# A change to a kernel

A Trainium2 kernel in Tile for eight cores. Each change is traced through the code before it is run; then its result is given, and at the end why.

## The inputs

From the reference program:

~~~python
D_MODEL = 1024
BATCH = 1
SEQ = 1024
DEPTH = 1
N_M = 4
HD_M = 128
MW = N_M * HD_M
MLSTM_CHUNK = 128
CONV_W = 5
N_A = 4
HD_A = 64
AW = N_A * 2 * HD_A
D_MIX = MW + AW
Q_BLOCK = 128
REL_BUCKETS = 32
REL_MAX_DIST = 128
D_FF = 4 * D_MODEL
EPS = 1e-6
C_QK_M = 0
C_V_M = 2 * MW
C_O_M = 3 * MW
C_G = 4 * MW
C_Q_A = C_G + 4 * N_M
C_K_A = C_Q_A + AW
C_V_A = C_K_A + AW
D_IN = C_V_A + AW
kernel_name = 'hybrid_mlstm_diffattn_block'
_drawn_inputs = setup_float32
def setup_float32(seed: int = 0) -> dict:
    key = jax.random.key(0)
    ks = jax.random.split(key, 20)
    f32 = jnp.float32
    nrm = lambda k, s, sc: jax.random.normal(k, s, f32) * sc
    forget_base = jnp.array([0.0, 1.0, 0.0, 1.0], f32)[:, None] * jnp.linspace(3.0, 6.0, N_M, dtype=f32)[None, :]
    return {
        'x': nrm(ks[0], (BATCH, SEQ, D_MODEL), 1.0),
        'norm1_g': 1.0 + nrm(ks[1], (DEPTH, D_MODEL), 0.02),
        'w_in': nrm(ks[2], (DEPTH, D_MODEL, D_IN), D_MODEL ** -0.5),
        'conv_w': nrm(ks[3], (DEPTH, CONV_W, 2 * MW), CONV_W ** -0.5),
        'conv_b': nrm(ks[4], (DEPTH, 2 * MW), 0.01),
        'gate_b': forget_base[None] + nrm(ks[5], (DEPTH, 4, N_M), 0.1),
        'mlstm_norm_g': 1.0 + nrm(ks[6], (DEPTH, MW), 0.02),
        'q_norm_g': 1.0 + nrm(ks[7], (DEPTH, HD_A), 0.02),
        'k_norm_g': 1.0 + nrm(ks[8], (DEPTH, HD_A), 0.02),
        'lambdas': nrm(ks[9], (DEPTH, 4, HD_A), 0.1),
        'diff_norm_g': 1.0 + nrm(ks[10], (DEPTH, AW), 0.02),
        'rel_bias': nrm(ks[11], (REL_BUCKETS, N_A), 0.5),
        'w_out': nrm(ks[12], (DEPTH, D_MIX, D_MODEL), D_MIX ** -0.5),
        'norm2_g': 1.0 + nrm(ks[13], (DEPTH, D_MODEL), 0.02),
        'w_ff1': nrm(ks[14], (DEPTH, D_MODEL, D_FF), D_MODEL ** -0.5),
        'w_ff2': nrm(ks[15], (DEPTH, D_FF, D_MODEL), D_FF ** -0.5),
    }
def setup_float32(seed=0):
    import zlib
    import numpy as np
    out = dict(_drawn_inputs(seed))
    spreads = {}
    factors = {'conv_b': 8.0,
     'mlstm_norm_g': 7.942,
     'q_norm_g': 5.437,
     'k_norm_g': 5.831,
     'lambdas': 5.165,
     'diff_norm_g': 5.466,
     'norm2_g': 3.322}
    for name, (base, spread) in spreads.items():
        noise = np.random.default_rng([zlib.crc32(name.encode()), seed]).standard_normal(out[name].shape)
        drawn = base * np.exp(spread * noise) if base else spread * noise
        out[name] = __import__('jax').numpy.asarray(drawn.astype(out[name].dtype))
    for name, factor in factors.items():
        out[name] = (out[name] * factor).astype(out[name].dtype)
    return out
def setup_inputs():
    return {k: jnp.asarray(v).astype(jnp.bfloat16) for k, v in setup_float32(0).items()}
~~~

## The kernel

This version passes the check below. Parts that the changes do not touch are left out, as marked.

~~~python
import numpy as np
import ml_dtypes
import concourse.bass as bass
import concourse.tile as tile
from concourse import mybir
from concourse.libnrt import (
    PhysicalAddress,
    get_dma_mask_from_physical,
    logical_to_physical_core_id,
)
F32 = mybir.dt.float32
BF = mybir.dt.bfloat16
HF = mybir.dt.float16
I32 = mybir.dt.int32
ALU = mybir.AluOpType
ACT = mybir.ActivationFunctionType
AX = mybir.AxisListType
EPS = 1e-6
NEG = -1e30
C_O = 1536
C_G = 2048
C_QA = 2064
C_KA = 2576
C_VA = 3088
DBG = None
def input_shard_spec():
    head = ("core_a", "core_b")
    return {
        "gate_b": (None, None, head),
        "mlstm_norm_g": (None, head),
        "diff_norm_g": (None, head),
        "rel_bias": (None, head),
    }
def _bucket(rel):
    nb, me = 16, 8
    n = np.abs(rel)
    nf = np.maximum(n, 1).astype(np.float32)
    large = me + (
        np.log(nf / np.float32(me)) / np.float32(np.log(128 / me)) * np.float32(nb - me)
    ).astype(np.int32)
    large = np.minimum(large, nb - 1)
    return np.where(rel > 0, nb, 0) + np.where(n < me, n, large)
# ... lines 43 to 45 left out
    eye = np.eye(128, dtype=np.float32)
# ... lines 47 to 69 left out
def kernel(tc: tile.TileContext, ins: dict, outs: list) -> None:
    nc = tc.nc
    out = outs[0]
    PE, V, S, G, Q = nc.tensor, nc.vector, nc.scalar, nc.gpsimd, nc.sync
# ... lines 74 to 76 left out
    strips = nc.dram_tensor("strips", [1, 2048], BF, kind="Internal")
    flr_d = nc.dram_tensor("flr_d", [1, 1024], F32, kind="Internal")
# ... lines 79 to 85 left out
    sb = ctx.enter_context(tc.sbuf_pool(name="sb", bufs=1))
    rot = ctx.enter_context(tc.sbuf_pool(name="rot", bufs=4))
# ... lines 88 to 90 left out
    def pst(name="w"):
        return ps.tile([128, 512], F32, tag="w", name=name)
    gmine = sb.tile([128, 2], F32, name="gmine")
    gpeer = sb.tile([128, 2], F32, name="gpeer")
    kmine = sb.tile([128, 512], HF, name="kmine")
    kpeer = sb.tile([128, 512], HF, name="kpeer")
    cmine = sb.tile([128, 129], BF, name="cmine")
    cpeer = sb.tile([128, 129], BF, name="cpeer")
    va = sb.tile([128, 516], BF, name="va")
    vap = sb.tile([128, 516], BF, name="vap")
    rm = sb.tile([128, 4, 128], BF, name="rm")
    ra = sb.tile([128, 4, 128], BF, name="ra")
# ... lines 103 to 110 left out
    def arms():
        for arm in tc.SwitchCoreId([mybir.EngineType.Pool], n=256):
            rank = arm.logical % 8
            base = arm.logical - rank
            def target(r, arm=arm, base=base):
                phys = logical_to_physical_core_id(base + r, arm.node_id_4)
                pa = PhysicalAddress.from_phys(phys, node_id=arm.node_id_4)
                return pa, get_dma_mask_from_physical(arm.pa.phys, phys)
            yield rank, target
    def pair_send(sem, dst, src):
        for rank, target in arms():
            pa, mask = target(rank ^ 1)
            cc.remote_dma(
                dst[:], src[:], remote_sem=sem, pid=pa.pnc, routing_id=pa.rid, dma_engine_mask=mask
            )
    def arrived(sem, dst):
        cc.wait_inc(sem, 16, acquire=[dst[:]])
# ... lines 128 to 143 left out
    one = sb.tile([128, 2], F32, name="one")
    V.memset(one[:, 0:1], 1.0)
    mhalf = sb.tile([128, 8], F32, name="mhalf")
    V.memset(mhalf[:], -0.5)
    warm = sb.tile([128, 1], F32, name="warm")
    S.activation(warm[:], one[:, 0:1], ACT.Softplus)
    cmain = sb.tile([128, 704], BF, name="cmain")
    xr4 = sb.tile([128, 4, 1024], BF, tag="t8a", name="xr4")
    xr = [xr4[:, i, :] for i in range(4)]
    xh = sb.tile([2, 1024], BF, tag="t2a", name="xh")
# ... lines 154 to 156 left out
        Q.dma_start(out=xr[i], in_=xt[bass.ds(n, 1)].rearrange("a p d -> (a p) d"))
    S.dma_start(out=cmain[:], in_=t_main[bass.ds(half, 1)].rearrange("a p c -> (a p) c"))
    rg1 = sb.tile([8, 128], BF, name="rg1")
    S.dma_start(out=rg1[:], in_=ins["norm1_g"].rearrange("o (k p) -> (o k) p", p=128))
    S.dma_start(out=xh[:], in_=x[bass.ds(512 - half * 2, 2), :])
    rows = sb.tile([24, 128], BF, name="rows")
# ... lines 163 to 165 left out
    wg = sb.tile([128, 8, 16], BF, name="wg")
    Q.dma_start(out=wg[:], in_=w_in[:, C_G : C_G + 16].rearrange("(k p) c -> p k c", p=128))
    gbt = sb.tile([128, 4], BF, name="gbt")
    Q.dma_start(out=gbt[:], in_=ins["gate_b"][0].rearrange("g o -> o g").to_broadcast([128, 4]))
    h128 = head * 128
    def wslice(name, col):
        t = sb.tile([128, 8, 128], BF, tag={"wka": "t2b", "wkm": "t2c", "wqa": "t2d"}.get(name, name), name=name)
        Q.dma_start(out=t[:], in_=w_in[:, bass.ds(h128 + col, 128)].rearrange("(k p) c -> p k c", p=128))
        return t
    wka = wslice("wka", C_KA)
    rbt = sb.tile([32, 1], BF, name="rbt")
    Q.dma_start(out=rbt[:], in_=ins["rel_bias"][:, :])
    oh = sb.tile([32, 2176], BF, tag="t4a", name="oh")
    Q.dma_start(out=oh[:], in_=t_onehot[bass.ds(half, 1)].rearrange("a p c -> (a p) c"))
    Q.dma_start(out=rows[0:5, :], in_=cw[:, hc])
    Q.dma_start(out=rows[5:10, :], in_=cw[:, hc2])
    Q.dma_start(out=rows[14:22, :], in_=ins["norm2_g"].rearrange("o (k p) -> (o k) p", p=128))
    wqa = wslice("wqa", C_QA)
    G.dma_start(out=rows[10:11, :], in_=cb[:, hc])
    G.dma_start(out=rows[11:12, :], in_=cb[:, hc2])
    G.dma_start(out=rows[12:13, :], in_=ins["mlstm_norm_g"][:, :])
    G.dma_start(out=rows[13:14, :], in_=ins["diff_norm_g"][:, :])
# ... lines 188 to 190 left out
    wkm = wslice("wkm", 512)
    wvm = wslice("wvm", 1024)
    wqm = wslice("wqm", 0)
    wva = wslice("wva", C_VA)
    wog = wslice("wog", C_O)
    lvt = sb.tile([128, 4, 64], BF, name="lvt")
# ... lines 197 to 200 left out
    xres = sb.tile([128, 1024], BF, name="xres")
    nr = nc.s_assert_within((3 - head) + half * (head * 2 + 1), 0, 7)
    def wpiece(src, name, after=None):
        t = ring.tile([128, 4096], BF, tag="wff", name=name)
        if after is not None:
            G.tensor_copy(t[0:1, 0:1], after[0:1, 0:1])
        Q.dma_start(out=t[:].rearrange("p (k c) -> p k c", c=src.shape[1]), in_=src.rearrange("(k p) c -> p k c", p=128))
        return t[:].rearrange("p (k c) -> p k c", c=src.shape[1])
    wo, w1 = [], []
    def load_wo(n, after):
        wo.append(wpiece(ins["w_out"][0][n * 512 : n * 512 + 512, :], f"wo{n}", after))
    def load_w1(c, after):
        w1.append(wpiece(ins["w_ff1"][0][:, c * 512 : c * 512 + 512], f"w1_{c}", after))
    perm, eye = cmain[:, 0:128], cmain[:, 128:256]
    tri = [cmain[:, 256:384], cmain[:, 384:512]]
    flip, blk2 = cmain[:, 512:640], cmain[:, 640:642]
    rowmap = cmain[0:24, 642:666]
    junk = sb.tile([128, 1024], BF, name="junk")
    junk2 = sb.tile([128, 512], BF, tag="t1a", name="junk2")
    def rsqrt_g(dst, total, eps):
        G.tensor_scalar(dst, total, eps, None, ALU.add)
        G.tensor_tensor(dst, dst, mhalf[0 : dst.shape[0], 0 : dst.shape[1]], ALU.pow)
# ... lines 223 to 228 left out
    qaug = [sb.tile([128, 512], HF, name=f"qaug{m}") for m in range(2)]
    kaug = [sb.tile([128, 1024], HF, name=f"kaug{m}") for m in range(2)]
# ... lines 231 to 234 left out
    zer = sb.tile([128, 512], BF, name="zer")
    V.memset(zer[:], 0.0)
    lfp = sb.tile([128, 14], F32, name="lfp")
    V.memset(lfp[:, 0:6], 0.0)
    vm = sb.tile([128, 516], BF, name="vm")
# ... lines 240 to 244 left out
    ones = sb.tile([128, 128], F32, name="ones")
# ... lines 246 to 251 left out
    cpre = sb.tile([128, 128], F32, name="cpre")
    cneg = sb.tile([128, 128], F32, name="cneg")
    csel = sb.tile([2, 2, 128], F32, name="csel")
    eye2 = sb.tile([2, 2], F32, name="eye2")
    permf = sb.tile([128, 128], F32, name="permf")
    def keep_warm(n):
        wu = pacc.tile([128, 512], F32, tag="acc0", name="wu")
        for _ in range(n):
            PE.matmul(wu[:], lhsT=zer[:, 0:128], rhs=zer[:], start=True, stop=True)
    def bank(b, name):
        return pacc.tile([128, 512], F32, tag=f"acc{b}", name=name)
    def tl(i):
        return slice(i * 128, i * 128 + 128)
    keep_warm(8)
    gps = pst("gps")
    PE.matmul(gps[:, 0:8], lhsT=rg1[:], rhs=cmain[0:8, 128:136], start=True, stop=True)
    g1 = sb.tile([128, 8], F32, name="g1")
    ssq = sb.tile([128, 10], F32, name="ssq")
    rsth = sb.tile([2, 1], F32, name="rsth")
    hT = sb.tile([128, 8, 512], HF, tag="t8b", name="hT")
    hTh = sb.tile([128, 8, 2], HF, name="hTh")
    def x_squares(i):
        S.activation(junk[:, 0:512], xr[i][:, 0:512], ACT.Square, accum_out=ssq[:, 2 * i : 2 * i + 1])
        V.tensor_tensor_reduce(
            out=junk2[:], in0=xr[i][:, 512:1024], in1=xr[i][:, 512:1024], scale=1.0, scalar=0.0,
            op0=ALU.mult, op1=ALU.add, accum_out=ssq[:, 2 * i + 1 : 2 * i + 2],
        )
    def x_flip(i):
        tps = []
        for b in range(2):
            tp = pst("tp")
            for q in range(4):
                k = b * 4 + q
                PE.matmul(tp[:, tl(q)], lhsT=xr[i][:, tl(k)], rhs=perm, start=True, stop=True)
            tps.append(tp)
        return tps
    def x_out_v(i, tp, k, q, n):
        V.tensor_tensor(
            hT[:, k + q : k + q + n, tl(i)], tp[:, q * 128 : q * 128 + n * 128].rearrange("p (q c) -> p q c", c=128),
            g1[:, k + q : k + q + n].unsqueeze(2).to_broadcast([128, n, 128]), ALU.mult,
        )
    def x_out_s(i, tp, qs_):
        for q in qs_:
            S.activation(hT[:, 4 + q, tl(i)], tp[:, tl(q)], ACT.Copy, scale=g1[:, 4 + q : 5 + q])
# ... lines 296 to 308 left out
    sps_ = bank(2, "sps")
    PE.matmul(sps_[:, 0:8], lhsT=permf[:], rhs=ssq[:, 0:8], start=True, stop=True)
    msq = sb.tile([128, 4], F32, name="msq")
    r1 = sb.tile([128, 4], F32, name="r1")
    V.tensor_reduce(msq[:], sps_[:, 0:8].rearrange("p (i c) -> p i c", c=2), AX.X, ALU.add)
    V.tensor_scalar(msq[:], msq[:], 1.0 / 1024, EPS, ALU.mult, ALU.add)
    G.tensor_tensor(r1[:], msq[:], mhalf[:, 0:4], ALU.pow)
# ... lines 316 to 320 left out
    wgs = sb.tile([128, 8, 4], BF, name="wgs")
    gb4 = sb.tile([128, 4], F32, name="gb4")
    wg_f = wg[:].rearrange("p k (g h) -> p k g h", h=4)
    for d, base in ((0, hA), (1, hB)):
        V.tensor_copy(
            wgs[:, :, 2 * d : 2 * d + 2].unsqueeze(3), wg_f[:, :, bass.ds(base, 2), bass.ds(head, 1)]
        )
    for d, base in ((0, hA), (1, hB)):
        V.tensor_copy(gb4[:, 2 * d : 2 * d + 2], gbt[:, bass.ds(base, 2)])
    stp = sb.tile([1, 2048], BF, tag="t4b", name="stp")
    def strip(n):
        bp = pst("bp")
        PE.matmul(bp[0:1, :], lhsT=rbt[:], rhs=oh[:, n * 512 : n * 512 + 512], start=True, stop=True)
        return bp
# ... lines 335 to 338 left out
    PE.matmul(vps[:, 24:25], lhsT=oh[:, 2048:2176], rhs=rbt[:], start=True, stop=True)
    V.tensor_scalar(cpre[:], tri[0], 0.0, None, ALU.is_equal)
    V.tensor_scalar_mul(cneg[:], eye, -1.0)
    V.tensor_copy(csel[:], cmain[0:2, 128:130].unsqueeze(2).to_broadcast([2, 2, 128]))
    S.copy(stp[:, 1024:1536], bp2[0:1, :])
    V.tensor_copy(stp[:, 1536:2048], bp3[0:1, :])
    Q.dma_start(out=strips[:, 1024:2048], in_=stp[:, 1024:2048])
    vec = sb.tile([128, 25], F32, name="vec")
    gsc = sb.tile([128, 4], F32, name="gsc")
    far = vec[:, 24:25]
    gq, gk = vec[:, 22:23], gsc[:, 3:4]
    g2 = vec[:, 14:22]
    diag = sb.tile([128, 10, 128], BF, name="diag")
    def proj_part(pp, w, ks):
        for k in ks:
            PE.matmul(pp[:], lhsT=w[:, k, :], rhs=hT[:, k, :], start=(k == 0), stop=(k == 7))
    def row_part(pr, w, i):
        for k in range(8):
            PE.matmul(pr[:, tl(i)], lhsT=hT[:, k, tl(i)], rhs=w[:, k, :], start=(k == 0), stop=(k == 7))
    def qk_squares(pp):
        sq = rot.tile([128, 512], BF, tag="sq", bufs=2, name="sq")
        S.activation(sq[:], pp[:], ACT.Square)
        return sq
    def qk_sums(sq):
        sp = pst("sp")
        for i in range(4):
            PE.matmul(sp[:, 2 * i : 2 * i + 2], lhsT=sq[:, tl(i)], rhs=blk2, start=True, stop=True)
        return sp
    def qk_rstd(sp):
        sc = rot.tile([128, 8], F32, tag="sc", bufs=2, name="sc")
        V.tensor_tensor(
            sc[:].rearrange("p (i c) -> p i c", c=2), sp[:, 0:8].rearrange("p (i c) -> p i c", c=2),
            eps4[:].unsqueeze(2).to_broadcast([128, 4, 2]), ALU.add,
        )
        G.tensor_tensor(sc[:], sc[:], mhalf[:], ALU.pow)
        return sc
    def spread(src, n):
        rb = rot.tile([128, 512], HF, tag="rb", bufs=2, name="rb")
        V.tensor_copy(rb[:].rearrange("p (a c) -> p a c", a=n), src[:].unsqueeze(2).to_broadcast([128, n, 512 // n]))
        return rb
    def across(rb):
        rp = pst("rp")
        for i in range(4):
            PE.matmul(rp[:, tl(i)], lhsT=rb[:, tl(i)], rhs=eye, start=True, stop=True)
        rr = rot.tile([128, 512], HF, tag="rr", bufs=2, name="rr")
        S.copy(rr[:], rp[:])
        return rr
    pcs = [sb.tile([128, 516], BF, name=f"pc{n}") for n in range(2)]
    for pc in pcs:
        G.memset(pc[:, 514:516], 0.0)
    def conv_halo(w):
        ph = pst("ph")
        for k in range(8):
            PE.matmul(ph[:, 0:2], lhsT=w[:, k, :], rhs=hTh[:, k, :], start=(k == 0), stop=(k == 7))
        return ph
    def conv_scale(pc, pp, ph):
        V.tensor_tensor(pc[:, 2:514], pp[:], rx[:], ALU.mult)
        V.tensor_copy(pc[:, 0:2], ph[:, 0:2])
    def conv_out(pc, which):
        cp = pst("cp")
        PE.matmul(
            cp[:], lhsT=rows[:, :], rhs=cmain[0:24, 652 + which : 653 + which].to_broadcast([24, 512]),
            start=True, stop=False,
        )
        for j in range(5):
            PE.matmul(cp[:], lhsT=diag[:, which * 5 + j, :], rhs=pc[:, j : j + 512], start=False, stop=(j == 4))
        th = rot.tile([128, 512], BF, tag="th", bufs=2, name="th")
        S.activation(th[:], cp[:], ACT.Tanh, scale=0.5)
        return cp, th
    def silu(cp, th, dst):
        V.scalar_tensor_tensor(dst[:], th[:], 1.0, cp[:], ALU.add, ALU.mult)
    def scale_rows(dst, pr):
        for i in range(4):
            S.activation(dst[:, i, 0:128], pr[:, tl(i)], ACT.Copy, scale=r1[:, i : i + 1])
# ... lines 413 to 418 left out
    gts = sb.tile([128, 4, 4], F32, name="gts")
# ... lines 420 to 425 left out
    S.activation(l1, fg, ACT.Softplus, scale=-1.0)
    S.activation(warm[:], lfp[:, 6:7], ACT.Exp, scale=-1.0)
    V.tensor_copy(vec[:], vps[:, 0:25])
    eps4 = sb.tile([128, 4], F32, name="eps4")
    V.tensor_scalar_mul(eps4[:], msq[:], 64 * EPS)
    rb1 = spread(r1, 4)
    rhalf = sb.tile([128, 4], F32, name="rhalf")
# ... lines 433 to 445 left out
    near_st = sb.tile([128, 896], BF, name="near_st")
    near_ts = sb.tile([128, 896], BF, name="near_ts")
    near_r = sb.tile([128, 128], BF, name="near_r")
    near_d = sb.tile([128, 128], HF, name="near_d")
    def hankel(col, width):
        a = strips[:, :]
        return bass.AP(tensor=a.tensor, offset=col, ap=[[1, 128], [1, width]])
    Q.dma_start(out=near_ts[:], in_=hankel(1024, 896))
    Q.dma_start(out=strips[:, 0:1024], in_=stp[:, 0:1024])
    Q.dma_start(out=near_r[:], in_=hankel(512, 128))
    Q.dma_start(out=near_st[:], in_=hankel(0, 896))
    Q.dma_start(out=xres[:], in_=xt[bass.ds(nr, 1)].rearrange("a p d -> (a p) d"))
# ... lines 458 to 463 left out
    rx = sb.tile([128, 512], HF, name="rx")
# ... lines 465 to 468 left out
    scq = qk_rstd(spq)
    S.copy(rx[:], rpx[:])
    V.scalar_tensor_tensor(kmine[:], ppk[:], gk, rrk[:], ALU.mult, ALU.mult)
    pair_send(cc.sems[1], kpeer, kmine)
    prh = sb.tile([2, 2], HF, name="prh")
    V.tensor_scalar(prh[:], cmain[0:2, 674:676], rsth[:, 0:1], 32.0, ALU.mult, ALU.mult)
# ... lines 475 to 480 left out
    tph = pst("tph")
    for k in range(8):
        PE.matmul(tph[:, 2 * k : 2 * k + 2], lhsT=xh[:, tl(k)], rhs=prh[:], start=True, stop=True)
    pre = gc[:, 0:8].rearrange("p (i d) -> p i d", d=2)
    acol = sb.tile([128, 4, 2], F32, name="acol")
    nf = sb.tile([128, 4, 2], F32, name="nf")
    LNC = float(np.log(0.25 * 128.0 ** -0.5))
    ab = sb.tile([128, 4, 2], F32, name="ab")
# ... lines 489 to 496 left out
    for m in range(2):
        G.tensor_copy(kaug[m][own[m], 0:512], kmine[own[m], :])
    ppm = pst("pp")
    proj_part(ppm, wkm, range(5))
    rbq = spread(scq, 8)
    rrq = across(rbq)
    proj_part(ppm, wkm, range(5, 8))
    ph = conv_halo(wkm)
    def queries(m):
        V.scalar_tensor_tensor(
            qaug[m][own[m], :], ppq[own[m], :], gq[own[m], :], rrq[own[m], :], ALU.mult, ALU.mult
        )
    queries(0)
    conv_scale(pcs[0], ppm, ph)
    arow = pst("arow")
    for i in range(4):
        PE.matmul(arow[0:2, tl(i)], lhsT=acol[:, i, :], rhs=cneg[:], start=True, stop=True)
    ar = sb.tile([2, 512], F32, name="ar")
    S.copy(ar[:], arow[0:2, :])
    mrow = sb.tile([2, 2, 512], F32, tag="t4c", name="mrow")
    bcs = [sb.tile([128, 512], F32, name=f"bcs{d}") for d in range(2)]
    e = [[sb.tile([128, 512], BF, name=f"e{d}{j}") for j in range(4)] for d in range(2)]
    def maxima(d):
        b = bank(d, f"b{d}")
        PE.matmul(b[:], lhsT=csel[:, d, :], rhs=mrow[:, d, :], start=True, stop=True)
        S.copy(bcs[d][:], b[:])
        return b
    def mask(d, b):
        PE.matmul(
            b[:], lhsT=eye, rhs=tri[d].unsqueeze(1).to_broadcast([128, 4, 128]), start=False, stop=True,
            skip_group_check=True,
        )
    def decays(d, b):
        for j in range(4):
            lo, hi = (0, j * 128) if d else (j * 128 + 128, 512)
            if hi > lo:
                S.activation(e[d][j][:, lo:hi], bcs[d][:, lo:hi], ACT.Exp, bias=ab[:, j, d : d + 1])
        for j in range(4):
            S.activation(e[d][j][:, tl(j)], b[:, tl(j)], ACT.Exp, bias=ab[:, j, d : d + 1])
    mxl = sb.tile([128, 2, 2, 4], F32, name="mxl")
    mxn = sb.tile([128, 2, 4], BF, name="mxn")
    def row_max(r, m, i):
        lp = pst("lp")
        PE.matmul(
            lp[:], lhsT=qaug[m][:, tl(i)], rhs=kaug[m][:, r * 512 : r * 512 + 512], start=True, stop=(r == 1),
        )
        if r == 0:
            c = (3 - i) * 128
            PE.matmul(lp[:], lhsT=flip, rhs=near_ts[:, c : c + 512], start=False, stop=True)
        elif i == 0:
            PE.matmul(lp[:, 0:128], lhsT=eye, rhs=near_d[:], start=False, stop=True, skip_group_check=True)
        V.tensor_reduce(mxl[:, m, r, i : i + 1], lp[:], AX.X, ALU.max)
    def max_row(m):
        V.scalar_tensor_tensor(mxn[:, m, :], mxl[:, m, 1, :], far, mxl[:, m, 0, :], ALU.add, ALU.max)
        mr = pst("mrw")
        for i in range(4):
            PE.matmul(mr[0:1, tl(i)], lhsT=mxn[:, m, i : i + 1], rhs=eye, start=True, stop=True)
        S.activation(qaug[m][a0[m] : a0[m] + 1, :], mr[0:1, :], ACT.Copy, scale=-1.0)
    row_max(0, 0, 0)
    cvk = conv_out(pcs[0], 1)
    queries(1)
    row_max(0, 0, 1)
    V.tensor_tensor_scan(mrow[:, 1, ::-1], ar[:, ::-1], ar[:, ::-1], 3.0e38, ALU.min, ALU.min)
    prv = pst("pr")
    row_part(prv, wvm, 0)
    row_part(prv, wvm, 1)
    row_max(0, 0, 2)
    b1 = maxima(1)
    row_part(prv, wvm, 2)
    V.tensor_copy(gmine[:, 0:1], bcs[1][:, 0:1])
    V.tensor_scalar_mul(gmine[:, 1:2], bcs[1][:, 0:1], -1.0)
    pair_send(cc.sems[0], gpeer, gmine)
    wb = sb.tile([128, 1], F32, name="wb")
    V.tensor_scalar(wb[:], bcs[1][:, 0:1], LNC, None, ALU.add)
    wst = sb.tile([128, 4], F32, name="wst")
    S.activation(wst[:], acol[:, :, 1], ACT.Exp, bias=wb[:, 0:1])
    kmT = sb.tile([128, 512], BF, name="kmT")
    silu(*cvk, kmT)
    row_part(prv, wvm, 3)
    scale_rows(vm4, prv)
    row_max(0, 0, 3)
    mask(1, b1)
    ppm = pst("pp")
    proj_part(ppm, wqm, range(3))
    kt = pst("kt")
    kr = sb.tile([128, 4, 128], BF, name="kr")
    for j in range(4):
        PE.matmul(kt[:, tl(j)], lhsT=kmT[:, tl(j)], rhs=eye, start=True, stop=True)
    for j in range(4):
        S.activation(kr[:, j, :], kt[:, tl(j)], ACT.Copy, scale=wst[:, j : j + 1])
# ... lines 587 to 590 left out
    load_wo(0, gpeer)
    load_wo(1, gpeer)
    row_max(0, 1, 0)
    for j in (0, 1, 2, 3, 4):
        V.tensor_scalar_mul(diag[:, j, :], eye, vec[:, j : j + 1])
    proj_part(ppm, wqm, range(3, 6))
    row_max(0, 1, 1)
    V.tensor_tensor_scan(mrow[:, 0, :], ar[:], ar[:], gpeer[0:2, 0:1], ALU.min, ALU.min)
    proj_part(ppm, wqm, range(6, 8))
    ph = conv_halo(wqm)
    conv_scale(pcs[1], ppm, ph)
    flr = sb.tile([128, 8], F32, name="flr")
    for d in range(2):
        Q.dma_start(out=flr_d[:, d * 512 : d * 512 + 512], in_=mrow[d : d + 1, d, :])
    Q.dma_start(out=flr[:], in_=flr_d[0].rearrange("(c p) -> p c", p=128))
    decays(1, b1)
    row_max(0, 1, 2)
    cs = pst("cs")
    for j in range(4):
        PE.matmul(cs[:, 0:129], lhsT=kr[:, j, :], rhs=vm4[:, j, :], start=(j == 0), stop=(j == 3))
    S.copy(cmine[:], cs[:, 0:129])
    pair_send(cc.sems[2], cpeer, cmine)
    b0 = maxima(0)
    row_max(0, 1, 3)
    cvq = conv_out(pcs[1], 0)
    qmT = sb.tile([128, 512], BF, name="qmT")
    V.tensor_scalar(near_d[:], near_r[:], far, None, ALU.subtract)
    mask(0, b0)
    row_max(1, 0, 0)
    prv = pst("pr")
    row_part(prv, wva, 0)
    row_max(1, 0, 1)
    silu(*cvq, qmT)
    row_part(prv, wva, 1)
    row_max(1, 0, 2)
    row_part(prv, wva, 2)
    row_max(1, 0, 3)
    row_part(prv, wva, 3)
    scale_rows(va4, prv)
    pair_send(cc.sems[3], vap, va)
    row_max(1, 1, 0)
    qs = sb.tile([128, 512], BF, tag="t1a", name="qs")
    S.activation(qs[:], bcs[0][:], ACT.Exp, bias=gpeer[:, 1:2])
    G.tensor_tensor(qs[:], qs[:], qmT[:], ALU.mult)
    decays(0, b0)
    prv = pst("pr")
    sig = sb.tile([128, 4, 128], BF, name="sig")
    row_part(prv, wog, 0)
    max_row(0)
    row_max(1, 1, 1)
    row_part(prv, wog, 1)
    row_max(1, 1, 2)
    row_part(prv, wog, 2)
    row_max(1, 1, 3)
    row_part(prv, wog, 3)
    for i in range(4):
        S.activation(sig[:, i, :], prv[:, tl(i)], ACT.Tanh, scale=rhalf[:, i : i + 1])
# ... lines 648 to 652 left out
    G.tensor_scalar(sig[:], sig[:], 1.0, None, ALU.add)
    flo = sb.tile([128, 4, 2], F32, name="flo")
    def zero_banks(tiles):
        for t in tiles:
            PE.matmul(t[:], lhsT=zer[:, 0:128], rhs=zer[:], start=True, stop=True)
    def slot(tiles, g):
        return tiles[g // 3][:, (g % 3) * 129 : (g % 3) * 129 + 129]
    def pv(tiles, g, lhsT, rhs):
        PE.matmul(slot(tiles, g), lhsT=lhsT, rhs=rhs, start=False, stop=True, skip_group_check=True)
# ... lines 662 to 664 left out
    def flush():
        d, j, w, lo, hi = held.pop(0)
        for i in range(lo // 128, hi // 128):
            pv(acc, d * 4 + i, w[:, tl(i)], vm4[:, j, :])
    def weights(m, j):
        lp = pst("lt")
        PE.matmul(lp[:], lhsT=kaug[m][:, tl(j)], rhs=qaug[m][:], start=True, stop=(j > 3))
        if j < 4:
            c = (3 - j) * 128
            PE.matmul(lp[:], lhsT=flip, rhs=near_st[:, c : c + 512], start=False, stop=True)
        elif j == 4:
            PE.matmul(lp[:, 0:128], lhsT=eye, rhs=near_d[:], start=False, stop=True, skip_group_check=True)
        pt = rot.tile([128, 512], BF, tag="pt", bufs=5, name="pt")
        S.activation(pt[:], lp[:], ACT.Exp, bias=far if j > 3 else 0.0)
        late.append((m, j, pt))
    def values():
        m, j, pt = late.pop(0)
        vv = va4[:, j, :] if j < 4 else rva[:, j - 4, :]
        for i in range(4):
            pv(acc2, m * 4 + i, pt[:, tl(i)], vv)
    for j in range(4):
        sp = pst("ms")
        PE.matmul(sp[:], lhsT=kmT[:, tl(j)], rhs=qmT[:], start=True, stop=True)
        for d in (1, 0):
            lo, hi = (0, j * 128 + 128) if d else (j * 128, 512)
            w = rot.tile([128, 512], BF, tag="bw", bufs=4, name="mw")
            V.tensor_tensor(w[:, lo:hi], sp[:, lo:hi], e[d][j][:, lo:hi], ALU.mult)
            held.append((d, j, w, lo, hi))
            if len(held) > 2:
# ... lines 694 to 702 left out
    max_row(1)
    den = sb.tile([128, 2, 4], F32, name="den")
# ... lines 705 to 710 left out
    st_m = sb.tile([128, 4, 128], BF, name="st_m")
    st_a = sb.tile([128, 4, 128], BF, name="st_a")
    def squares(hs, ss, i):
        S.activation(junk[:, 0:128], hs[:], ACT.Square, accum_out=ss[:, i : i + 1])
    def back(mx, tp, i):
        PE.matmul(tp[:, tl(i)], lhsT=mx[:], rhs=perm, start=True, stop=True)
    ssm = sb.tile([128, 4], F32, name="ssm")
    rsm = sb.tile([128, 4], F32, name="rsm")
    has, hsm = [], []
    for i in range(4):
        ha = rot.tile([128, 128], F32, tag="ha", name="ha")
# ... lines 722 to 726 left out
    for i in range(4):
        hs = rot.tile([128, 128], F32, tag="hs", name="hs")
        V.scalar_tensor_tensor(hs[:], slot(acc, 4 + i)[:, 0:128], den[:, 1, i : i + 1], has[i][:], ALU.mult, ALU.add)
        hsm.append(hs)
    weights(0, 4)
    acc2 = [bank(b, f"acca{b}") for b in range(3)]
    zero_banks(acc2)
    for i in range(4):
# ... lines 735 to 738 left out
    G.tensor_scalar(rsm[:], ssm[:], 128 * EPS, None, ALU.add)
    G.tensor_tensor(rsm[:], rsm[:], mhalf[:, 0:4], ALU.pow)
    for j in range(5, 8):
        values()
        weights(0, j)
    mxs = []
    for i in range(4):
        mx = rot.tile([128, 128], BF, tag="mx", name="mx")
        V.scalar_tensor_tensor(mx[:], hsm[i][:], rsm[:, i : i + 1], sig[:, i, :], ALU.mult, ALU.mult)
        mxs.append(mx)
    values()
    weights(1, 0)
    tm = pst("tm")
    for i in range(4):
# ... lines 753 to 755 left out
    lm = sb.tile([128, 2, 64], F32, name="lm")
    V.tensor_tensor(lm[:], lvt[:, 0:3:2, :], lvt[:, 1:4:2, :], ALU.mult)
    le = sb.tile([128, 2], F32, name="le")
    V.tensor_reduce(le[:], lm[:], AX.X, ALU.add)
    S.activation(le[:], le[:], ACT.Exp)
    nlam = sb.tile([128, 1], F32, name="nlam")
# ... lines 762 to 766 left out
    fin = [sb.tile([128, 8, b - a], BF, tag=f"{('t8a', 't4a', 't4b')[n]}", name=f"fin{n}") for n, (a, b) in enumerate(cols)]
    for f in fin:
        G.memset(f[:].rearrange("p r c -> p (r c)").bitcast(F32), 0.0)
    for j in range(1, 8):
        values()
        weights(1, j)
    while late:
        values()
    op = [pst(f"op{b}") for b in range(2)]
    def out_proj(ph):
        for c in range(8):
            dst = op[c // 4][:, (c % 4) * 128 : (c % 4) * 128 + 128]
            d = slice(c * 128, c * 128 + 128)
            if ph == 0:
                PE.matmul(dst, lhsT=xres[:, d], rhs=eye, start=False, stop=True, skip_group_check=True)
                continue
            for k in range(4):
                PE.matmul(
                    dst, lhsT=wo[ph - 1][:, k, d], rhs=(rm if ph == 1 else ra)[:, k, :],
                    start=False, stop=True, skip_group_check=True,
                )
    ad = sb.tile([128, 2, 4], F32, name="ad")
# ... lines 789 to 792 left out
    ratio = sb.tile([128, 4], F32, name="ratio")
# ... lines 794 to 798 left out
    ssa = sb.tile([128, 4], F32, name="ssa")
    rsa = sb.tile([128, 4], F32, name="rsa")
    epa = sb.tile([128, 4], F32, name="epa")
    has, hsa = [], []
    for i in range(4):
        ha = rot.tile([128, 128], F32, tag="ha", name="ha2")
        S.copy(ha[:], slot(acc2, i)[:, 0:128])
        has.append(ha)
    for i in range(4):
        hs = rot.tile([128, 128], F32, tag="hs", name="hs2")
# ... lines 809 to 816 left out
    for b in range(2):
        g = slice(2 * b, 2 * b + 2)
        G.tensor_tensor(rsa[:, g], ssa[:, g], epa[:, g], ALU.add)
        G.tensor_tensor(rsa[:, g], rsa[:, g], mhalf[:, 0:2], ALU.pow)
        for i in (2 * b, 2 * b + 1):
            mx = rot.tile([128, 128], BF, tag="mx", name="mx2")
# ... lines 823 to 832 left out
    h2T = sb.tile([128, 8, 128], BF, tag="t2b", name="h2T")
    xhi = sb.tile([128, 8, 128], BF, tag="t2c", name="xhi")
    xlo = sb.tile([128, 8, 128], BF, tag="t2d", name="xlo")
# ... lines 836 to 843 left out
    for b in range(2):
        hi = xhi[:, 4 * b : 4 * b + 4, :].rearrange("p q c -> p (q c)")
        S.copy(hi, op[b][:])
        V.tensor_tensor(xlo[:, 4 * b : 4 * b + 4, :].rearrange("p q c -> p (q c)"), op[b][:], hi, ALU.subtract)
# ... lines 848 to 851 left out
    uT = sb.tile([128, 32, 128], BF, tag="t8b", name="uT")
    x2 = sb.tile([128, 1024], F32, tag="t4c", name="x2")
    s2 = sb.tile([128, 4], F32, name="s2")
    for c in range(8):
# ... lines 856 to 862 left out
        rl = rot.tile([128, 512], F32, tag="rl", bufs=2, name="rl")
        S.activation(rl[:], up[:], ACT.Relu)
        V.tensor_tensor(uT[:, c * 4 : c * 4 + 4, :].rearrange("p q c -> p (q c)"), rl[:], rl[:], ALU.mult)
        if c == 1:
            for b in range(2):
                xp = pst("xp")
                for q in range(4):
                    t = slice(q * 128, q * 128 + 128)
                    PE.matmul(xp[:, t], lhsT=xhi[:, 4 * b + q, :], rhs=eye, start=True, stop=False)
                    PE.matmul(xp[:, t], lhsT=xlo[:, 4 * b + q, :], rhs=eye, start=False, stop=True)
                S.copy(x2[:, b * 512 : b * 512 + 512], xp[:])
                S.activation(junk[:, 0:512], xp[:], ACT.Square, accum_out=s2[:, b : b + 1])
            V.tensor_tensor(s2[:, 2:3], s2[:, 0:1], s2[:, 1:2], ALU.add)
# ... lines 876 to 903 left out
        Q.dma_start(out=orow[:, :, a:b], in_=fin[n][:])
# ... lines 905 to 909 left out
~~~

## The check

Each version is built for the chip and then run in the instruction-level simulator with its race detector on. The run must end, and the outputs must be finite and agree with the reference within bounds. A version can fail by a data race, a semaphore race, a deadlock, NaN or inf, wrong values, a read of memory that it has not written, or a refusal by the build. The simulator fills memory that was never written with NaN and refuses most reads of bytes that still belong to an earlier tile. Tile gives a tile its slot at its first write; tiles of one tag take their slots in the order in which the code first writes them, while other ready work may be reordered; a deadlock over slots is found when the kernel is built. The race detector takes semaphore waits and drains, with what follows from them, as order. Queue order serves between TensorE's matmuls and transposes, except in the row-tile case below; on another engine it does not order a compute instruction's write after an earlier compute instruction's read, whatever the distance. It also counts as data races, when nothing orders them, two engines on one PSUM bank and 32-partition quadrant, reads included; two matmuls from different row tiles of one tiling mode into one bank and quadrant; and two Pool instructions in which different Q7 cores both read or both write the same 16 partitions, the cores being counted from each operand's start partition. A wait on an engine's compute instruction covers its earlier compute instructions. Most reads of SBUF or PSUM bytes last written under another tensor's name are refused, padding included.

## Change 1, to the kernel above

~~~diff
--- before.py
+++ after.py
@@ -251,8 +251,6 @@
         G.memset(kaug[m][a0[m] : a0[m] + 1, :].bitcast(F32), one16)
     cpre = sb.tile([128, 128], F32, name="cpre")
     cneg = sb.tile([128, 128], F32, name="cneg")
-    csel = sb.tile([2, 2, 128], F32, name="csel")
-    eye2 = sb.tile([2, 2], F32, name="eye2")
     permf = sb.tile([128, 128], F32, name="permf")
     def keep_warm(n):
         wu = pacc.tile([128, 512], F32, tag="acc0", name="wu")
@@ -310,9 +308,6 @@
     PE.matmul(sps_[:, 0:8], lhsT=permf[:], rhs=ssq[:, 0:8], start=True, stop=True)
     msq = sb.tile([128, 4], F32, name="msq")
     r1 = sb.tile([128, 4], F32, name="r1")
-    V.tensor_reduce(msq[:], sps_[:, 0:8].rearrange("p (i c) -> p i c", c=2), AX.X, ALU.add)
-    V.tensor_scalar(msq[:], msq[:], 1.0 / 1024, EPS, ALU.mult, ALU.add)
-    G.tensor_tensor(r1[:], msq[:], mhalf[:, 0:4], ALU.pow)
     x_out_v(3, tps[0], 0, 0, 4)
     x_out_s(3, tps[1], range(2))
     x_out_v(3, tps[1], 4, 2, 2)
@@ -325,6 +320,9 @@
         V.tensor_copy(
             wgs[:, :, 2 * d : 2 * d + 2].unsqueeze(3), wg_f[:, :, bass.ds(base, 2), bass.ds(head, 1)]
         )
+    V.tensor_reduce(msq[:], sps_[:, 0:8].rearrange("p (i c) -> p i c", c=2), AX.X, ALU.add)
+    V.tensor_scalar(msq[:], msq[:], 1.0 / 1024, EPS, ALU.mult, ALU.add)
+    G.tensor_tensor(r1[:], msq[:], mhalf[:, 0:4], ALU.pow)
     for d, base in ((0, hA), (1, hB)):
         V.tensor_copy(gb4[:, 2 * d : 2 * d + 2], gbt[:, bass.ds(base, 2)])
     stp = sb.tile([1, 2048], BF, tag="t4b", name="stp")
@@ -339,7 +337,6 @@
     PE.matmul(vps[:, 24:25], lhsT=oh[:, 2048:2176], rhs=rbt[:], start=True, stop=True)
     V.tensor_scalar(cpre[:], tri[0], 0.0, None, ALU.is_equal)
     V.tensor_scalar_mul(cneg[:], eye, -1.0)
-    V.tensor_copy(csel[:], cmain[0:2, 128:130].unsqueeze(2).to_broadcast([2, 2, 128]))
     S.copy(stp[:, 1024:1536], bp2[0:1, :])
     V.tensor_copy(stp[:, 1536:2048], bp3[0:1, :])
     Q.dma_start(out=strips[:, 1024:2048], in_=stp[:, 1024:2048])
@@ -468,19 +465,19 @@
     spq = qk_sums(sqq)
     scq = qk_rstd(spq)
     S.copy(rx[:], rpx[:])
+    prh = sb.tile([2, 2], HF, name="prh")
+    V.tensor_scalar(prh[:], cmain[0:2, 674:676], rsth[:, 0:1], 32.0, ALU.mult, ALU.mult)
     V.scalar_tensor_tensor(kmine[:], ppk[:], gk, rrk[:], ALU.mult, ALU.mult)
     pair_send(cc.sems[1], kpeer, kmine)
-    prh = sb.tile([2, 2], HF, name="prh")
-    V.tensor_scalar(prh[:], cmain[0:2, 674:676], rsth[:, 0:1], 32.0, ALU.mult, ALU.mult)
+    tph = pst("tph")
+    for k in range(8):
+        PE.matmul(tph[:, 2 * k : 2 * k + 2], lhsT=xh[:, tl(k)], rhs=prh[:], start=True, stop=True)
     gc = pst("gc")
     for s in range(4):
         PE.matmul(
             gc[:, 0:8], lhsT=ones[:] if s else cpre[:], rhs=lfp[:, 6 - 2 * s : 14 - 2 * s],
             start=(s == 0), stop=(s == 3),
         )
-    tph = pst("tph")
-    for k in range(8):
-        PE.matmul(tph[:, 2 * k : 2 * k + 2], lhsT=xh[:, tl(k)], rhs=prh[:], start=True, stop=True)
     pre = gc[:, 0:8].rearrange("p (i d) -> p i d", d=2)
     acol = sb.tile([128, 4, 2], F32, name="acol")
     nf = sb.tile([128, 4, 2], F32, name="nf")
@@ -496,11 +493,27 @@
     V.tensor_scalar(ab[:], acol[:], LNC, None, ALU.add)
     for m in range(2):
         G.tensor_copy(kaug[m][own[m], 0:512], kmine[own[m], :])
+    def spread_a(d):
+        arow = pst("arow")
+        for i in range(4):
+            PE.matmul(
+                arow[:, tl(i)], lhsT=acol[:, i, d : d + 1].to_broadcast([128, 128]), rhs=cneg[:], start=True, stop=True
+            )
+        return arow
     ppm = pst("pp")
-    proj_part(ppm, wkm, range(5))
+    proj_part(ppm, wkm, range(4))
+    near_q = rot.tile([128, 1024], BF, tag="rl", bufs=2, name="near_q")
+    nqs = []
+    for c, n in ((0, 512), (512, 384)):
+        nq = pst("nq")
+        PE.matmul(nq[:, 0:n], lhsT=flip, rhs=near_ts[:, c : c + n], start=True, stop=True)
+        nqs.append((c, n, nq))
+    arow1 = spread_a(1)
     rbq = spread(scq, 8)
     rrq = across(rbq)
-    proj_part(ppm, wkm, range(5, 8))
+    for c, n, nq in nqs:
+        S.copy(near_q[:, c : c + n], nq[:, 0:n])
+    proj_part(ppm, wkm, range(4, 8))
     ph = conv_halo(wkm)
     def queries(m):
         V.scalar_tensor_tensor(
@@ -508,42 +521,39 @@
         )
     queries(0)
     conv_scale(pcs[0], ppm, ph)
-    arow = pst("arow")
-    for i in range(4):
-        PE.matmul(arow[0:2, tl(i)], lhsT=acol[:, i, :], rhs=cneg[:], start=True, stop=True)
-    ar = sb.tile([2, 512], F32, name="ar")
-    S.copy(ar[:], arow[0:2, :])
-    mrow = sb.tile([2, 2, 512], F32, tag="t4c", name="mrow")
     bcs = [sb.tile([128, 512], F32, name=f"bcs{d}") for d in range(2)]
     e = [[sb.tile([128, 512], BF, name=f"e{d}{j}") for j in range(4)] for d in range(2)]
-    def maxima(d):
-        b = bank(d, f"b{d}")
-        PE.matmul(b[:], lhsT=csel[:, d, :], rhs=mrow[:, d, :], start=True, stop=True)
-        S.copy(bcs[d][:], b[:])
-        return b
-    def mask(d, b):
-        PE.matmul(
-            b[:], lhsT=eye, rhs=tri[d].unsqueeze(1).to_broadcast([128, 4, 128]), start=False, stop=True,
-            skip_group_check=True,
-        )
-    def decays(d, b):
+    bmk = sb.tile([128, 2, 512], F32, tag="t4c", name="bmk")
+    def maxima(d, arow, first):
+        ts = slice(None, None, -1) if d else slice(None)
+        V.tensor_tensor_scan(bcs[d][:, ts], arow[:, ts], arow[:, ts], first, ALU.min, ALU.min)
+    def mask(d):
+        G.tensor_tensor(
+            bmk[:, d, :].rearrange("p (i c) -> p i c", c=128), bcs[d][:].rearrange("p (i c) -> p i c", c=128),
+            tri[d].unsqueeze(1).to_broadcast([128, 4, 128]), ALU.add,
+        )
+    def decays(d):
         for j in range(4):
             lo, hi = (0, j * 128) if d else (j * 128 + 128, 512)
             if hi > lo:
                 S.activation(e[d][j][:, lo:hi], bcs[d][:, lo:hi], ACT.Exp, bias=ab[:, j, d : d + 1])
         for j in range(4):
-            S.activation(e[d][j][:, tl(j)], b[:, tl(j)], ACT.Exp, bias=ab[:, j, d : d + 1])
+            S.activation(e[d][j][:, tl(j)], bmk[:, d, tl(j)], ACT.Exp, bias=ab[:, j, d : d + 1])
     mxl = sb.tile([128, 2, 2, 4], F32, name="mxl")
     mxn = sb.tile([128, 2, 4], BF, name="mxn")
     def row_max(r, m, i):
         lp = pst("lp")
         PE.matmul(
-            lp[:], lhsT=qaug[m][:, tl(i)], rhs=kaug[m][:, r * 512 : r * 512 + 512], start=True, stop=(r == 1),
+            lp[:], lhsT=qaug[m][:, tl(i)], rhs=kaug[m][:, r * 512 : r * 512 + 512], start=True, stop=True,
         )
         if r == 0:
             c = (3 - i) * 128
-            PE.matmul(lp[:], lhsT=flip, rhs=near_ts[:, c : c + 512], start=False, stop=True)
-        elif i == 0:
+            V.tensor_tensor_reduce(
+                out=junk[:, 0:512], in0=lp[:], in1=near_q[:, c : c + 512], scale=1.0, scalar=-3.0e38,
+                op0=ALU.add, op1=ALU.max, accum_out=mxl[:, m, r, i : i + 1],
+            )
+            return
+        if i == 0:
             PE.matmul(lp[:, 0:128], lhsT=eye, rhs=near_d[:], start=False, stop=True, skip_group_check=True)
         V.tensor_reduce(mxl[:, m, r, i : i + 1], lp[:], AX.X, ALU.max)
     def max_row(m):
@@ -553,16 +563,8 @@
             PE.matmul(mr[0:1, tl(i)], lhsT=mxn[:, m, i : i + 1], rhs=eye, start=True, stop=True)
         S.activation(qaug[m][a0[m] : a0[m] + 1, :], mr[0:1, :], ACT.Copy, scale=-1.0)
     row_max(0, 0, 0)
+    maxima(1, arow1, 3.0e38)
     cvk = conv_out(pcs[0], 1)
-    queries(1)
-    row_max(0, 0, 1)
-    V.tensor_tensor_scan(mrow[:, 1, ::-1], ar[:, ::-1], ar[:, ::-1], 3.0e38, ALU.min, ALU.min)
-    prv = pst("pr")
-    row_part(prv, wvm, 0)
-    row_part(prv, wvm, 1)
-    row_max(0, 0, 2)
-    b1 = maxima(1)
-    row_part(prv, wvm, 2)
     V.tensor_copy(gmine[:, 0:1], bcs[1][:, 0:1])
     V.tensor_scalar_mul(gmine[:, 1:2], bcs[1][:, 0:1], -1.0)
     pair_send(cc.sems[0], gpeer, gmine)
@@ -570,20 +572,20 @@
     V.tensor_scalar(wb[:], bcs[1][:, 0:1], LNC, None, ALU.add)
     wst = sb.tile([128, 4], F32, name="wst")
     S.activation(wst[:], acol[:, :, 1], ACT.Exp, bias=wb[:, 0:1])
+    row_max(0, 0, 1)
+    prv = pst("pr")
+    row_part(prv, wvm, 0)
+    row_max(0, 0, 2)
+    row_part(prv, wvm, 1)
+    row_part(prv, wvm, 2)
+    queries(1)
     kmT = sb.tile([128, 512], BF, name="kmT")
     silu(*cvk, kmT)
+    row_max(0, 0, 3)
+    arow0 = spread_a(0)
     row_part(prv, wvm, 3)
     scale_rows(vm4, prv)
-    row_max(0, 0, 3)
-    mask(1, b1)
-    ppm = pst("pp")
-    proj_part(ppm, wqm, range(3))
-    kt = pst("kt")
-    kr = sb.tile([128, 4, 128], BF, name="kr")
-    for j in range(4):
-        PE.matmul(kt[:, tl(j)], lhsT=kmT[:, tl(j)], rhs=eye, start=True, stop=True)
-    for j in range(4):
-        S.activation(kr[:, j, :], kt[:, tl(j)], ACT.Copy, scale=wst[:, j : j + 1])
+    mask(1)
     arrived(cc.sems[1], kpeer)
     for m in range(2):
         G.tensor_copy(kaug[m][own[m], 512:1024], kpeer[own[m], :])
@@ -591,66 +593,64 @@
     load_wo(0, gpeer)
     load_wo(1, gpeer)
     row_max(0, 1, 0)
+    kt = pst("kt")
+    kr = sb.tile([128, 4, 128], BF, name="kr")
+    for j in range(4):
+        PE.matmul(kt[:, tl(j)], lhsT=kmT[:, tl(j)], rhs=eye, start=True, stop=True)
+    for j in range(4):
+        S.activation(kr[:, j, :], kt[:, tl(j)], ACT.Copy, scale=wst[:, j : j + 1])
+    decays(1)
     for j in (0, 1, 2, 3, 4):
         V.tensor_scalar_mul(diag[:, j, :], eye, vec[:, j : j + 1])
+    ppm = pst("pp")
+    proj_part(ppm, wqm, range(3))
+    row_max(0, 1, 1)
+    maxima(0, arow0, gpeer[:, 0:1])
+    mask(0)
     proj_part(ppm, wqm, range(3, 6))
-    row_max(0, 1, 1)
-    V.tensor_tensor_scan(mrow[:, 0, :], ar[:], ar[:], gpeer[0:2, 0:1], ALU.min, ALU.min)
+    row_max(0, 1, 2)
     proj_part(ppm, wqm, range(6, 8))
     ph = conv_halo(wqm)
     conv_scale(pcs[1], ppm, ph)
     flr = sb.tile([128, 8], F32, name="flr")
     for d in range(2):
-        Q.dma_start(out=flr_d[:, d * 512 : d * 512 + 512], in_=mrow[d : d + 1, d, :])
+        Q.dma_start(out=flr_d[:, d * 512 : d * 512 + 512], in_=bcs[d][0:1, :])
     Q.dma_start(out=flr[:], in_=flr_d[0].rearrange("(c p) -> p c", p=128))
-    decays(1, b1)
-    row_max(0, 1, 2)
     cs = pst("cs")
     for j in range(4):
         PE.matmul(cs[:, 0:129], lhsT=kr[:, j, :], rhs=vm4[:, j, :], start=(j == 0), stop=(j == 3))
     S.copy(cmine[:], cs[:, 0:129])
     pair_send(cc.sems[2], cpeer, cmine)
-    b0 = maxima(0)
     row_max(0, 1, 3)
+    V.tensor_scalar(near_d[:], near_r[:], far, None, ALU.subtract)
+    prv = pst("pr")
+    row_part(prv, wva, 0)
+    row_max(1, 0, 0)
+    row_part(prv, wva, 1)
     cvq = conv_out(pcs[1], 0)
     qmT = sb.tile([128, 512], BF, name="qmT")
-    V.tensor_scalar(near_d[:], near_r[:], far, None, ALU.subtract)
-    mask(0, b0)
-    row_max(1, 0, 0)
-    prv = pst("pr")
-    row_part(prv, wva, 0)
     row_max(1, 0, 1)
-    silu(*cvq, qmT)
-    row_part(prv, wva, 1)
+    row_part(prv, wva, 2)
     row_max(1, 0, 2)
-    row_part(prv, wva, 2)
-    row_max(1, 0, 3)
     row_part(prv, wva, 3)
     scale_rows(va4, prv)
     pair_send(cc.sems[3], vap, va)
-    row_max(1, 1, 0)
+    silu(*cvq, qmT)
+    row_max(1, 0, 3)
     qs = sb.tile([128, 512], BF, tag="t1a", name="qs")
     S.activation(qs[:], bcs[0][:], ACT.Exp, bias=gpeer[:, 1:2])
     G.tensor_tensor(qs[:], qs[:], qmT[:], ALU.mult)
-    decays(0, b0)
-    prv = pst("pr")
-    sig = sb.tile([128, 4, 128], BF, name="sig")
-    row_part(prv, wog, 0)
+    decays(0)
+    row_max(1, 1, 0)
+    row_max(1, 1, 1)
+    row_max(1, 1, 2)
     max_row(0)
-    row_max(1, 1, 1)
-    row_part(prv, wog, 1)
-    row_max(1, 1, 2)
-    row_part(prv, wog, 2)
     row_max(1, 1, 3)
-    row_part(prv, wog, 3)
-    for i in range(4):
-        S.activation(sig[:, i, :], prv[:, tl(i)], ACT.Tanh, scale=rhalf[:, i : i + 1])
     arrived(cc.sems[2], cpeer)
     load_w1(0, cpeer)
     arrived(cc.sems[3], vap)
     for c in (1, 2, 3, 4):
         load_w1(c, vap)
-    G.tensor_scalar(sig[:], sig[:], 1.0, None, ALU.add)
     flo = sb.tile([128, 4, 2], F32, name="flo")
     def zero_banks(tiles):
         for t in tiles:
@@ -674,7 +674,7 @@
             PE.matmul(lp[:], lhsT=flip, rhs=near_st[:, c : c + 512], start=False, stop=True)
         elif j == 4:
             PE.matmul(lp[:, 0:128], lhsT=eye, rhs=near_d[:], start=False, stop=True, skip_group_check=True)
-        pt = rot.tile([128, 512], BF, tag="pt", bufs=5, name="pt")
+        pt = rot.tile([128, 512], BF, tag="pt", bufs=6, name="pt")
         S.activation(pt[:], lp[:], ACT.Exp, bias=far if j > 3 else 0.0)
         late.append((m, j, pt))
     def values():
@@ -687,7 +687,7 @@
         PE.matmul(sp[:], lhsT=kmT[:, tl(j)], rhs=qmT[:], start=True, stop=True)
         for d in (1, 0):
             lo, hi = (0, j * 128 + 128) if d else (j * 128, 512)
-            w = rot.tile([128, 512], BF, tag="bw", bufs=4, name="mw")
+            w = rot.tile([128, 512], BF, tag="bw", bufs=3, name="mw")
             V.tensor_tensor(w[:, lo:hi], sp[:, lo:hi], e[d][j][:, lo:hi], ALU.mult)
             held.append((d, j, w, lo, hi))
             if len(held) > 2:
@@ -700,7 +700,6 @@
         pv(acc, i, qs[:, tl(i)], cpeer[:])
     while held:
         flush()
-    max_row(1)
     den = sb.tile([128, 2, 4], F32, name="den")
     denf = den[:].rearrange("p d i -> p (d i)")
     for b in range(3):
@@ -714,6 +713,10 @@
         S.activation(junk[:, 0:128], hs[:], ACT.Square, accum_out=ss[:, i : i + 1])
     def back(mx, tp, i):
         PE.matmul(tp[:, tl(i)], lhsT=mx[:], rhs=perm, start=True, stop=True)
+    weights(0, 4)
+    prv = pst("pr")
+    for i in range(4):
+        row_part(prv, wog, i)
     ssm = sb.tile([128, 4], F32, name="ssm")
     rsm = sb.tile([128, 4], F32, name="rsm")
     has, hsm = [], []
@@ -728,7 +731,10 @@
         hs = rot.tile([128, 128], F32, tag="hs", name="hs")
         V.scalar_tensor_tensor(hs[:], slot(acc, 4 + i)[:, 0:128], den[:, 1, i : i + 1], has[i][:], ALU.mult, ALU.add)
         hsm.append(hs)
-    weights(0, 4)
+    sig = sb.tile([128, 4, 128], BF, name="sig")
+    for i in range(4):
+        S.activation(sig[:, i, :], prv[:, tl(i)], ACT.Tanh, scale=rhalf[:, i : i + 1])
+    weights(0, 5)
     acc2 = [bank(b, f"acca{b}") for b in range(3)]
     zero_banks(acc2)
     for i in range(4):
@@ -738,16 +744,24 @@
         )
     G.tensor_scalar(rsm[:], ssm[:], 128 * EPS, None, ALU.add)
     G.tensor_tensor(rsm[:], rsm[:], mhalf[:, 0:4], ALU.pow)
-    for j in range(5, 8):
+    max_row(1)
+    gates = []
+    for i in range(4):
+        gt = rot.tile([128, 128], F32, tag="ha", name="gt")
+        V.scalar_tensor_tensor(gt[:], sig[:, i, :], 1.0, hsm[i][:], ALU.add, ALU.mult)
+        gates.append(gt)
+    mxs = []
+    for i in range(4):
+        mx = rot.tile([128, 128], BF, tag="mx", name="mx")
+        V.tensor_scalar_mul(mx[:], gates[i][:], rsm[:, i : i + 1])
+        mxs.append(mx)
+    for j in (6, 7):
         values()
         weights(0, j)
-    mxs = []
-    for i in range(4):
-        mx = rot.tile([128, 128], BF, tag="mx", name="mx")
-        V.scalar_tensor_tensor(mx[:], hsm[i][:], rsm[:, i : i + 1], sig[:, i, :], ALU.mult, ALU.mult)
-        mxs.append(mx)
     values()
     weights(1, 0)
+    values()
+    weights(1, 1)
     tm = pst("tm")
     for i in range(4):
         back(mxs[i], tm, i)
@@ -767,7 +781,7 @@
     fin = [sb.tile([128, 8, b - a], BF, tag=f"{('t8a', 't4a', 't4b')[n]}", name=f"fin{n}") for n, (a, b) in enumerate(cols)]
     for f in fin:
         G.memset(f[:].rearrange("p r c -> p (r c)").bitcast(F32), 0.0)
-    for j in range(1, 8):
+    for j in range(2, 8):
         values()
         weights(1, j)
     while late:
@@ -816,7 +830,7 @@
     ta = [pst(f"ta{b}") for b in range(2)]
     for b in range(2):
         g = slice(2 * b, 2 * b + 2)
-        G.tensor_tensor(rsa[:, g], ssa[:, g], epa[:, g], ALU.add)
+        V.tensor_tensor(rsa[:, g], ssa[:, g], epa[:, g], ALU.add)
         G.tensor_tensor(rsa[:, g], rsa[:, g], mhalf[:, 0:2], ALU.pow)
         for i in (2 * b, 2 * b + 1):
             mx = rot.tile([128, 128], BF, tag="mx", name="mx2")
@@ -831,8 +845,7 @@
     cctx.close()
     out_proj(2)
     h2T = sb.tile([128, 8, 128], BF, tag="t2b", name="h2T")
-    xhi = sb.tile([128, 8, 128], BF, tag="t2c", name="xhi")
-    xlo = sb.tile([128, 8, 128], BF, tag="t2d", name="xlo")
+    xhi = sb.tile([128, 8, 128], HF, tag="t2c", name="xhi")
     V.tensor_tensor(
         h2T[:, 0:4, :], op[0][:].rearrange("p (q c) -> p q c", c=128),
         g2[:, 0:4].unsqueeze(2).to_broadcast([128, 4, 128]), ALU.mult,
@@ -842,9 +855,7 @@
             h2T[:, 4 + q, :], op[1][:, q * 128 : q * 128 + 128], ACT.Copy, scale=g2[:, 4 + q : 5 + q]
         )
     for b in range(2):
-        hi = xhi[:, 4 * b : 4 * b + 4, :].rearrange("p q c -> p (q c)")
-        S.copy(hi, op[b][:])
-        V.tensor_tensor(xlo[:, 4 * b : 4 * b + 4, :].rearrange("p q c -> p (q c)"), op[b][:], hi, ALU.subtract)
+        V.tensor_copy(xhi[:, 4 * b : 4 * b + 4, :].rearrange("p q c -> p (q c)"), op[b][:])
     w2 = [
         [wpiece(ins["w_ff2"][0][c * 1024 : c * 1024 + 1024, n * 512 : n * 512 + 512], f"w2_{n}{c}", ra[:, 0, :] if n + c == 0 else None) for c in range(4)]
         for n in range(2)
@@ -868,8 +879,7 @@
                 xp = pst("xp")
                 for q in range(4):
                     t = slice(q * 128, q * 128 + 128)
-                    PE.matmul(xp[:, t], lhsT=xhi[:, 4 * b + q, :], rhs=eye, start=True, stop=False)
-                    PE.matmul(xp[:, t], lhsT=xlo[:, 4 * b + q, :], rhs=eye, start=False, stop=True)
+                    PE.matmul(xp[:, t], lhsT=xhi[:, 4 * b + q, :], rhs=eye, start=True, stop=True)
                 S.copy(x2[:, b * 512 : b * 512 + 512], xp[:])
                 S.activation(junk[:, 0:512], xp[:], ACT.Square, accum_out=s2[:, b : b + 1])
             V.tensor_tensor(s2[:, 2:3], s2[:, 0:1], s2[:, 1:2], ALU.add)
~~~

### Trace

1. The hunks, in order.
 - `csel` and `eye2` are deleted. The `msq`/`r1` lines move below the `wgs` copies.
 - `prh` and `tph` move ahead of `kmine`'s send and of `gc`.
 - New `spread_a(d)` puts −acol on all 128 partitions of a PSUM tile `arow`. New `near_q` [128,1024] BF, tag "rl", is filled through two `nq` PSUM tiles.
 - `ar` and `mrow` go. `maxima` scans `arow` into `bcs[d]`; `bmk`, tag "t4c", is filled on Pool by `mask`; `decays` reads `bmk`.
 - `row_max` with r == 0 becomes one `tensor_tensor_reduce` over `lp` and `near_q`.
 - `queries(1)`, `silu`, `kt`, `kr`, `ppm`, `decays`, `max_row` and the `wog` projection are reordered. `flr_d` is stored from `bcs[d][0:1, :]`.
 - "pt" goes from 5 to 6 slots and "bw" from 4 to 3. `weights(0, 5)` and `weights(1, 1)` come earlier.
 - `gates` (tag "ha") replaces the +1 on `sig`. One `rsa` add moves to VectorE. `xhi` becomes fp16 and `xlo` goes.

2. Removed names. The printed users of `csel` were its copy and the old `maxima`, both gone. `eye2` has no printed reader, and neither do `ar`, `mrow` or `xlo` after the edit. The unprinted lines cannot be judged. In the printed code `msq` is next read by `eps4`, and `r1` by `spread(r1, 4)`, both below the new place.

3. `prh` and `tph`. `prh` reads `rsth`, which the old code also read with only the `kmine` product and its send between. `tph` uses `xh` and `prh`, both written above it. `gc` still follows with its four matmuls. Closed.

4. `spread_a`. `lhsT=acol[:, i, d : d + 1].to_broadcast([128, 128])` with `rhs=cneg` gives sum_k acol[k]·(−eye[k,c]) = −acol[c] on every output row. Four 128-column blocks fill 512 fp32, one bank. Both operands are fp32 in SBUF. The result equals the old `arow` row d spread over all partitions.

5. The scan. Are its operands legal? `V.tensor_tensor_scan(bcs[d][:, ts], arow[:, ts], arow[:, ts], first, ALU.min, ALU.min)` takes `arow` twice, and `arow = pst("arow")` is a PSUM tile. The removed code first did `S.copy(ar[:], arow[0:2, :])` and scanned `ar` from SBUF. The Trainium skill's PSUM page says a VectorE instruction may take at most one tensor input from PSUM, and that with two the second is read as zeros with no error reported. `first` (3.0e38 or `gpeer[:, 0:1]`) is a scalar and does not count. So the instruction has two PSUM tensor inputs, outside that rule, in both calls. The printed code elsewhere avoids the shape: `rl` is copied out of `up` by Relu before `rl*rl`, and `ha` is copied out of `acc2` by `S.copy`.

6. What would follow if the scan were accepted? With a zero second input, each step is min(min(state, −a), 0), so `bcs` holds −max(m, 0). This stabiliser feeds `decays`, `wst`, `gmine`, `qs` and the `flr_d` store alike, so it largely cancels between numerator, denominator and floor. Wrong values are therefore not the likely form. A refusal of the operand pair is.

7. `near_q`. Size is 1024·2 = 2048 bytes, equal to `rl`'s 512·4. The slices are 0..512 and 512..896; `row_max` reads c = 384, 256, 128, 0, ending at 896 at most. The columns are all written before `row_max(0, 0, 0)`. `flip` is a permutation matrix by its use, so the bf16 copy loses nothing. The later `rl` tiles come after the last `row_max(0, 1, 3)`.

8. The new reduce. `lp` is in PSUM and `near_q` in SBUF, one PSUM input. op0 add, then max with a start of −3.0e38 into fp32 `mxl`, follows the form of `x_squares`. Writing the scratch `junk` beside ScalarE's use is ordered by Tile.

9. PSUM slots of tag "w". The pool's count is not printed; three accumulator banks leave at most five. Around `across(rbq)` the live tiles are `ppm`, two `nq` and `arow1`: four. Does `rp` then wait for ever? With five slots, `rp` takes the fifth. Later, `cp`, `prv` and one `lp` make three, and `cp` has its last read above the first write of `arow0`. `arow0`, `kt`, `ppm` and `lp` make four. No cycle appears.

10. `bmk` and the cross-core order. `mask` on Pool reads `bcs` and `tri`, both SBUF, and writes SBUF. 2·512·4 = 4096 bytes matches `x2`. `gmine` is sent before its peer's value is needed by `maxima(0, arow0, gpeer[:, 0:1])`, which stands after `load_wo(0, gpeer)`. The sends keep their semaphores, and no send depends on a later wait of the same pair.

11. "bw" and "pt". After the third append `len(held)` is 3, `flush` pops one, and the fourth `w` needs three slots in all: bufs=3 holds. For "pt", if the partly unprinted loop makes `weights(0, 0..3)`, then `weights(0, 4)` and `weights(0, 5)` make six, equal to bufs=6. From there each `values()` precedes a `weights`: 6, 7, (1,0), (1,1), then 2..7. All sixteen are emitted once.

12. `max_row`. `max_row(0)` follows `row_max(1, 0, 3)`, the last with m = 0. `max_row(1)` follows all m = 1 maxima and precedes `weights(1, 0)`. `near_d` is written before `row_max(1, 0, 0)`. Both orders are sound.

13. The gate and the tail. `gt` = (sig + 1)·hs, times `rsm`, equals the old product. "ha" has four slots; the `has` tiles are read before the `gates` write. `xhi` in fp16 keeps about 11 bits, and fp16 against bf16 `eye` is the pairing `rb` already uses. The `rsa` add on VectorE has SBUF operands.

14. SBUF. "pt" grows 1024 bytes and "bw" shrinks 1024; `ar` and `csel` go. No space question arises.

15. Ranking. Only step 5 stands: two PSUM tensor inputs in one VectorE scan, on every schedule. The forecast is refusal of that instruction. The doubt is whether it is enforced, since step 6 shows that an accepted scan could still give usable results.

Verdict before the run: the build refuses it (chance of passing: 39 in 100).

### Result

The version was refused by the build.

~~~text
AssertionError: tensor_tensor_scan: data0 and data1 cannot both be in PSUM
~~~

## Trying a fix

Step 5 found this fault: the message's data0 and data1 are the two `arow[:, ts]` inputs of `maxima`, both on the PSUM tile from `spread_a`. A repair must supply SBUF data; one copy inside `maxima` mends both calls, d = 1 and d = 0.

~~~diff
--- before.py
+++ after.py
@@ -525,7 +525,9 @@
     e = [[sb.tile([128, 512], BF, name=f"e{d}{j}") for j in range(4)] for d in range(2)]
     bmk = sb.tile([128, 2, 512], F32, tag="t4c", name="bmk")
+    ar = sb.tile([128, 512], F32, name="ar")
     def maxima(d, arow, first):
         ts = slice(None, None, -1) if d else slice(None)
-        V.tensor_tensor_scan(bcs[d][:, ts], arow[:, ts], arow[:, ts], first, ALU.min, ALU.min)
+        S.copy(ar[:], arow[:])
+        V.tensor_tensor_scan(bcs[d][:, ts], ar[:, ts], ar[:, ts], first, ALU.min, ALU.min)
     def mask(d):
         G.tensor_tensor(
~~~

Both scan inputs now lie in SBUF, as in the kernel before the change, and the fp32 copy keeps every value. `ar` takes 2048 bytes per partition, what the old `ar` took. Its second copy waits for the first scan, which is no cycle. The refusal came while the code was being traced, so a slot deadlock over tag "w" or a later fault may still show; step 9 rests on an unprinted slot count. Chance of passing: 73 in 100.

The patched version passed the check.

The run confirms that with both scan inputs in SBUF the build accepts `maxima`, and that the rest of change 1, slot counts included, passes; the patched version was not run on a chip. The patch cures the fault for the check. It gives up the scan straight from PSUM: ScalarE copies each `arow`, and the second copy into the one `ar` waits for the first scan. The printed code holds no other scan to mend.

## Why change 1 failed

The rule that decides the case is the builder's own: the two data operands of `tensor_tensor_scan` may not both lie in PSUM. The Trainium skill's PSUM page states the wider limit, at most one PSUM tensor input for a VectorE instruction.

Before the change, `S.copy(ar[:], arow[0:2, :])` kept both calls inside this rule, although they too gave one tile twice. Change 1 dropped that copy together with `mrow`.

On a chip. The build refuses this version, so no program exists and nothing reaches a chip.

The trace in hindsight. The forecast was right. Step 5 decided it, by following both data operands back to `pst("arow")`. The result settles the doubt in step 15, whether the limit is enforced at build.

Step 1 is false where it puts `tph` ahead of `kmine`'s send: `prh` moves ahead of that send, while `tph` stands after it and ahead only of `gc`. Nothing turned on this.

Steps 2, 9 and 11 rested partly on left-out lines: unseen users, the slot count of "w", and the early `weights` calls. The patched version passed with those lines unchanged.

To carry over. When a change drops the copy of a matmul result into SBUF and feeds the PSUM tile straight to a VectorE instruction, count that instruction's PSUM tensor inputs: a tile passed twice, as to `tensor_tensor_scan`, counts as two.
